# A change to a kernel

A Trainium2 kernel in raw Bass. Each change is traced through the code before it is run; then its result is given, and at the end why.

## The inputs

From the reference program:

~~~python
D_MODEL = 1024
BATCH = 1
SEQ = 512
DEPTH = 1
N_META = 16
RET_HEADS = 4
RET_QK_HEAD = 128
RET_V_HEAD = 256
RET_CHUNK = 128
ROPE_BASE = 10000.0
HY_WIDTH = D_MODEL
HY_SHORT_CONV = 3
HY_EMB_DIM = 33
HY_FILTER_ORDER = 64
HY_FAST_DECAY_PCT = 0.3
HY_SLOW_DECAY_PCT = 1.5
HY_DECAY_TARGET = 1e-2
N_EXPERTS = 16
EC_CAPACITY = 2
D_FF_EXPERT = 2 * D_MODEL
RMS_EPS = 1e-6
RET_QK_W = RET_HEADS * RET_QK_HEAD
RET_V_W = RET_HEADS * RET_V_HEAD
IN_SPLITS = (RET_QK_W, RET_QK_W, RET_V_W, RET_V_W, 3 * HY_WIDTH, D_MODEL, D_MODEL)
IN_PROJ_W = sum(IN_SPLITS)
kernel_name = 'hybrid_retention_hyena_ecmoe_encoder'
_drawn_inputs = setup_inputs
def setup_inputs(seed: int = 0) -> dict:
    key = jax.random.key(seed)
    ks = iter(jax.random.split(key, 40))
    f32 = jnp.float32
    L = DEPTH
    def nrm(shape, scale):
        return jax.random.normal(next(ks), shape, f32) * scale
    hh = jnp.arange(RET_HEADS, dtype=f32)
    decay_base = jnp.log(2.0 ** (5.0 + hh) - 1.0)
    return {
        'x': nrm((BATCH, SEQ, D_MODEL), 1.0),
        'meta_tokens': nrm((N_META, D_MODEL), 1.0),
        'norm1_g': 1.0 + nrm((L, D_MODEL), 0.01),
        'w_in': nrm((L, D_MODEL, IN_PROJ_W), D_MODEL ** -0.5),
        'ret_decay_fwd': decay_base[None] + nrm((L, RET_HEADS), 0.1),
        'ret_decay_bwd': decay_base[None] + nrm((L, RET_HEADS), 0.1),
        'ret_head_norm_g': 1.0 + nrm((L, RET_V_W), 0.01),
        'w_ret_out': nrm((L, RET_V_W, D_MODEL), RET_V_W ** -0.5),
        'hy_conv_w': nrm((L, HY_SHORT_CONV, 3 * HY_WIDTH), HY_SHORT_CONV ** -0.5),
        'hy_conv_b': nrm((L, 3 * HY_WIDTH), 0.01),
        'hy_filt_w1': nrm((L, HY_EMB_DIM, HY_FILTER_ORDER), HY_EMB_DIM ** -0.5),
        'hy_filt_b1': nrm((L, HY_FILTER_ORDER), 0.01),
        'hy_filt_w2': nrm((L, HY_FILTER_ORDER, HY_FILTER_ORDER), HY_FILTER_ORDER ** -0.5),
        'hy_filt_b2': nrm((L, HY_FILTER_ORDER), 0.01),
        'hy_filt_w3': nrm((L, HY_FILTER_ORDER, HY_FILTER_ORDER), HY_FILTER_ORDER ** -0.5),
        'hy_filt_b3': nrm((L, HY_FILTER_ORDER), 0.01),
        'hy_filt_freq': 1.0 + nrm((L, HY_FILTER_ORDER), 0.01),
        'hy_filt_w4': nrm((L, HY_FILTER_ORDER, 2 * HY_WIDTH), 0.1 * HY_FILTER_ORDER ** -0.5),
        'hy_skip': nrm((L, HY_WIDTH), 1.0),
        'w_hy_out': nrm((L, HY_WIDTH, D_MODEL), HY_WIDTH ** -0.5),
        'w_o': nrm((L, D_MODEL, D_MODEL), D_MODEL ** -0.5),
        'norm2_g': 1.0 + nrm((L, D_MODEL), 0.01),
        'w_router': nrm((L, D_MODEL, N_EXPERTS), D_MODEL ** -0.5),
        'w_exp_gate': nrm((L, N_EXPERTS, D_MODEL, D_FF_EXPERT), D_MODEL ** -0.5),
        'w_exp_up': nrm((L, N_EXPERTS, D_MODEL, D_FF_EXPERT), D_MODEL ** -0.5),
        'w_exp_down': nrm((L, N_EXPERTS, D_FF_EXPERT, D_MODEL), D_FF_EXPERT ** -0.5),
        'final_norm_g': 1.0 + nrm((D_MODEL,), 0.01),
    }
def setup_inputs(seed=0):
    import zlib
    import numpy as np
    out = dict(_drawn_inputs(seed))
    spreads = {}
    factors = {'norm1_g': 4.359,
     'ret_head_norm_g': 64.0,
     'hy_conv_b': 5.168,
     'hy_filt_b1': 8.0,
     'hy_filt_b2': 8.0,
     'hy_filt_b3': 8.0,
     'hy_filt_freq': 8.0,
     'norm2_g': 40.832,
     'final_norm_g': 31.413}
    for name, (base, spread) in spreads.items():
        noise = np.random.default_rng([zlib.crc32(name.encode()), seed]).standard_normal(out[name].shape)
        drawn = base * np.exp(spread * noise) if base else spread * noise
        out[name] = __import__('jax').numpy.asarray(drawn.astype(out[name].dtype))
    for name, factor in factors.items():
        out[name] = (out[name] * factor).astype(out[name].dtype)
    return out
~~~

## The kernel

This version passes the check below. Parts that the changes do not touch are left out, as marked.

~~~python
from contextlib import ExitStack
import concourse.bass as bass
from concourse import mybir
F32 = mybir.dt.float32
F16 = mybir.dt.float16
BF16 = mybir.dt.bfloat16
U32 = mybir.dt.uint32
ALU = mybir.AluOpType
ACT = mybir.ActivationFunctionType
AX_X = mybir.AxisListType.X
D, SEQ, NMETA, HEADS, DK, DV = 1024, 512, 16, 4, 128, 256
T = SEQ + NMETA
E, FF = 16, 2048
CAP = 2 * T // E
ROUNDS = -(-CAP // 8)
EPS = 1e-6
KD = D // 128
TS = [(0, NMETA)] + [(NMETA + 128 * i, 128) for i in range(SEQ // 128)]
NT = len(TS)
HT = T // 2
KT = HT // 3
NK = T // KT
FS = [(0, 128), (128, 128), (256, 16), (272, 128), (400, 128)]
GF = 272
CUT = TS[3][0]
P0 = 512 - CUT
CW = 256
HALF = 512
UW = TS[-1][0] + T
U0 = TS[-1][0]
W_S = 2.0 ** 8
Z_S = 2.0 ** -2
F_S = 2.0 ** 6
G_S = 2.0 ** -8
YA_S = 2.0 ** -4
# ... lines 36 to 39 left out
TWO_PI = 6.283185307179586
PI_HI = 6.28125
# ... lines 42 to 48 stand in the diff
    for hf in range(2):
        for part in (1, 2, 0):
            out += [("w_in", 3072 + D * part + HALF * hf + CW * c) for c in range(2)]
# ... lines 52 to 64 left out
RING = 4
SLOTS = 6
# ... lines 67 to 83 stand in the diff
                if part == 2 and i == 0:
                    continue
# ... lines 86 to 137 left out
JOBS = job_list()
AT = {name: n for n, (name, _, _) in enumerate(JOBS)}
NJ = len(JOBS)
LAST_JOB = []
for _n in range(NCH):
# ... lines 143 to 152 left out
    elif _n < C_O:
        _g = "GA" if _n < C_B else "GB"
        _c, _o = divmod(_n - (C_A if _n < C_B else C_B), 2)
# ... lines 156 to 163 stand in the diff
        "dec_exp dec_ln dec_neg mask_arg mask_ready rot_mul rot_a rot_ready v_evac sc_ready sq_ready rms_root rms_inv "
        "silu_ready og_ready yain_prod yain_hi yain_split gate_ready mix_a mix_b mix_sum mix_hi mix_split h_add hh_hi hh_lo sq_part sq_sum lg_done ss_done ht_evac xr_ready "
        "rms2_root rms2_inv xn2_ready logits_in lg_sub lg_exp lg_aff work_in "
# ... lines 167 to 169 left out
def build(nc, A, out, xt_rows, xn2_rows, h_rows):
    ctx = ExitStack()
    with ctx:
        base = (nc.sbuf_base + 63) // 64 * 64
        SM, XN, YA, YB = 0, 4096, 4096 + 21120, 4096 + 2 * 21120
        RAW = YB + 16896
        SPL = RAW + 24576
        TOP = SPL + 24576
        END = TOP + 6 * 16384
        FREE = RAW + 2 * 16384
        ctx.enter_context(nc.sbuf_tensor("arena", [128, (END + base - nc.sbuf_base) // 4 + 8], F32))
        def sb(name, shape, dt, off):
            return nc.alloc_sbuf_tensor_at(name, shape, dt, offset=base + off)
        S = {n: ctx.enter_context(nc.semaphore("s_" + n)) for n in SEMS}
        raw_in = [ctx.enter_context(nc.semaphore(f"s_raw_in{i}")) for i in range(3)]
        slot_in = [ctx.enter_context(nc.semaphore(f"s_slot_in{i}")) for i in range(SLOTS)]
        x_in_k = [ctx.enter_context(nc.semaphore(f"s_x_tile{k}")) for k in range(NT)]
        h_store = [ctx.enter_context(nc.semaphore(f"s_h_store{i}")) for i in range(3)]
        x_store = [ctx.enter_context(nc.semaphore(f"s_x_store{i}")) for i in range(NT)]
# ... lines 189 to 195 stand in the diff
        ss = sb("ss", [128, 8], F32, SM + 2176)
        root = sb("root", [128, 8], F32, SM + 2208)
        rinv = sb("rinv", [128, 8], F32, SM + 2240)
        dec = sb("dec", [128, 32], F32, SM + 2272)
        rgs = sb("rgs", [128, 8], F32, SM + 2400)
# ... lines 201 to 208 left out
        xnt = sb("xnt", [128, KD, 2, T], F16, XN)
        g2f = sb("g2f", [128, KD], F32, SM + 4032)
        wrt = sb("wrt", [128, KD, E], F32, SM + 3328)
        wrs = sb("wrs", [128, 2, KD, E], F16, SM + 2816)
        xt = sb("xt", [128, KD, T], F32, YB)
        rb = sb("rb", [128, T], F32, TOP + 4288)
        diag = sb("diag", [128, T], F32, TOP + 6400)
        xs = [sb(f"xs{i}", [128, T], F32, TOP + 8512 + 2112 * i) for i in range(4)]
        warm = sb("warm", [1, 8], F32, SM + 4064)
        dft_g = sb("dft_g", [128, NK, 4, GF], F16, YA)
        dft_z = [sb("dft_zc", [128, 3, 2, T], F16, YA + 13056), sb("dft_zs", [128, 3, 2, T], F16, TOP + 82880)]
        yain = sb("yain", [128, KD, 2, T], F16, YA)
        ht = sb("ht", [128, KD, T], F32, YA)
# ... lines 222 to 229 stand in the diff
        zeo = sb("zeo", [128, 2, 4, HT], F32, YB + 8448)
        xcur = sb("xcur", [128, KD, 2, CAP], F16, YA)
        hidt = sb("hidt", [128, 2, 16 * CAP], F16, YA + 2112)
        sg = sb("sg", [128, 16 * CAP], F32, YA + 6336)
# ... lines 234 to 252 left out
        htok = sb("htok", [128, NT, D], F32, TOP + 16960)
        gsp = sb("gsp", [128, NT, 2, HALF], F32, TOP + 41536)
        psp = sb("psp", [128, NT, 4, HALF], F16, TOP + 41536)
        win = sb("win_t", [128, NK, HALF], F32, TOP + 41536)
        feat = sb("feat", [33, T], F32, TOP + 53824)
        fpar = sb("fpar", [64, N_FP], F32, TOP + 55936)
        hdn = sb("hdn", [64, T], F32, TOP + 62016)
        w4 = sb("w4", [64, 2 * D], F32, TOP + 64128)
# ... lines 261 to 268 stand in the diff
        rs = sb("rs", [128, HEADS, T], F32, TOP)
        cosT = sb("cosT", [128, T], F32, TOP + 16960)
# ... lines 271 to 281 left out
        def pair(n, a=0, b=1024, p=128):
            q = n % 4
            return ps_all[0:p, 1024 * q + a:1024 * q + b]
        def full(n, p0=0, p1=128):
            q = n % 4
            return ps_all[p0:p1, 1024 * q + P0:1024 * q + P0 + T]
# ... lines 288 to 307 left out
        def _(sp):
# ... lines 309 to 319 left out
            for n in range(NCH):
# ... lines 321 to 328 left out
                if n == 7:
                    sp.wait_ge(S["tile_done"], AT[("Y", 0, 3)] + 1)
                    sp.dma_start(win[:, :, :], A["c_win"][:, :, 1, :]).then_inc(S["win"], 16)
                if n == 12:
                    sp.wait_ge(S["tile_done"], AT[("Z", 1, NT - 1)] + 1)
# ... lines 334 to 339 stand in the diff
                    load_first(n - C_A - 1)
                if n == C_B + 2:
                    sp.wait_ge(S["tile_done"], AT[("YA", KD - 1)] + 1)
                    sp.wait_ge(S["xt_saved"], 16)
# ... lines 344 to 346 left out
            sp.wait_ge(S["tile_done"], AT[("WO", 3)] + 1)
# ... lines 348 to 350 left out
            sp.wait_ge(S["tile_done"], AT[("WO", KD - 1)] + 1)
# ... lines 352 to 368 left out
            for k in range(1, NT):
                sp.wait_ge(S["fin_ready"], k)
                sp.dma_start(out[0, 128 * (k - 1):128 * k, :], hfin[:, k - 1, :]).then_inc(S["out_stored"], 16)
            sp.wait_ge(S["out_stored"], 16 * (NT - 1))
# ... lines 373 to 378 stand in the diff
            pool.wait_ge(S["x_raw"], KD)
            pool.dma_start(xt_rows.rearrange("(k p) t -> p k t", p=128), xt[:, :, :]).then_inc(S["xt_saved"], 16)
            for hf in range(2):
                for k in range(NK):
                    for i, dst in enumerate((fp_, fm_)):
                        n = 2 * (hf * NK + k) + i
# ... lines 385 to 391 stand in the diff
                    pool.wait_ge(S["u_used"], 12 * hf + 4 + i + 1)
                    if hf:
                        pool.wait_ge(S["tile_done"], AT[("ZT", 0, 2)] + 1)
# ... lines 395 to 414 left out
                    pool.wait_ge(S["sq_sum"], j - 1)
                nc.gpsimd.tensor_tensor(sqa[:, :], sqa[:, :], sqt[:, :], ALU.add).then_inc(S["sq_sum"], 1)
# ... lines 417 to 429 stand in the diff
                if e:
                    pool.wait_ge(S["xe_done"], e)
                pool.indirect_dma_start(xg[:, :], None, xn2_rows[:, :],
# ... lines 433 to 449 left out
                    add_rows(e - 2)
            add_rows(E - 2)
# ... lines 452 to 463 stand in the diff
                act.wait_ge(raw_in[n % 3], 16 * (n // 3 + 1))
# ... lines 465 to 488 stand in the diff
            def u_evac(u):
                hf, r = divmod(u, 12)
# ... lines 491 to 493 left out
                act.wait_ge(S["tile_done"], j + 1)
                if u >= 2:
                    act.wait_ge(S["u_used"], u - 1)
                nc.scalar.activation(upad[u % 2][:, 1:T + 1], full(j), ACT.Copy, scale=1.0 / W_S).then_inc(S["u_evac"], 1)
                nc.scalar.activation(acc[u % 2][:, :], full(j), ACT.Identity, scale=cw[:, ct:ct + 1],
                                     bias=par[:, C_CB + ct:C_CB + ct + 1]).then_inc(S["u_evac"], 1)
# ... lines 500 to 508 stand in the diff
            act.wait_ge(S["border"], 4)
            for hf in range(2):
                for part in range(3):
# ... lines 512 to 530 left out
                    if part == 1:
                        for g in range(4):
                            act.wait_ge(S["tile_done"], AT[("G", hf, g)] + 1)
# ... lines 534 to 538 left out
                        act.wait_ge(S["tile_done"], j + 1)
                        nc.scalar.activation(gsp[0:p, 2, :, :].rearrange("p a n -> p (a n)"), pair(j, p=p), ACT.Copy, scale=G_S).then_inc(S["g_mid"], 1)
                        for k in range(3):
                            j = AT[("ZT", hf, k)]
                            act.wait_ge(S["tile_done"], j + 1)
                            nc.scalar.activation(zt_t[0:KT, k, 0, :, :].rearrange("p a n -> p (a n)"), pair(j, p=KT), ACT.Copy,
                                                 scale=Z_S).then_inc(S["zt_hi"], 1)
# ... lines 546 to 566 left out
                    act.wait_ge(S["tile_done"], j + 1)
                    nc.scalar.activation(v[0:p, k, CW * c:CW * c + CW], pair(j, 0, CW, p), ACT.Copy, scale=1.0 / W_S).then_inc(S["v_evac"], 1)
            for hh in range(HEADS):
                for j2 in range(2):
                    j = AT[("O", hh, j2)]
                    act.wait_ge(S["tile_done"], j + 1)
                    if hh:
                        act.wait_ge(S["tile_done"], AT[("N", hh - 1)] + 1)
                    nc.scalar.activation(qk[:, hh + 4 * j2, :], full(j), ACT.Copy).then_inc(S["sq_ready"], 1)
# ... lines 576 to 582 stand in the diff
                    act.wait_ge(S["tile_done"], AT[("GR", j)] + 1)
                    if j >= 2:
# ... lines 585 to 591 left out
                    act.wait_ge(S["tile_done"], AT[("GA", j)] + 1)
# ... lines 593 to 599 left out
                    act.wait_ge(S["tile_done"], AT[("GB", j)] + 1)
# ... lines 601 to 615 left out
            def high_first(c):
                act.wait_ge(slot_in[c % SLOTS], 16 * (c // SLOTS + 1))
                if c >= RING:
                    act.wait_ge(S["chunk_used"], c - RING + 1)
                nc.scalar.activation(wh[c % RING][:, :], slot[c % SLOTS][:, :], ACT.Copy, scale=W_S).then_inc(S["w_hi"], 1)
            def high(e, c):
                act.wait_ge(slot_in[(c + 2) % SLOTS], e * 32 + 16 * ((c + 2) // SLOTS))
                act.wait_ge(S["chunk_used"], e * MOE_CH + c - RING - 3)
                nc.scalar.activation(wh[c % RING][:, :], slot[(c + 2) % SLOTS][:, :], ACT.Copy, scale=W_S).then_inc(S["w_hi"], 1)
# ... lines 625 to 635 left out
            act.wait_ge(S["tile_done"], AT[("GB", KD - 1)] + 1)
            high_first(0)
            for j in range(KD):
                if j == 1:
                    raw_hi(C_O + 3)
                if j == 2:
                    act.wait_ge(S["tile_done"], AT[("YB", KD - 1)] + 1)
                    high_first(1)
# ... lines 644 to 652 stand in the diff
                nc.scalar.activation(hsp[j % 2][:, 0, :], ht[:, j, :], ACT.Copy).then_inc(S["hh_hi"], 1)
                if j >= 2:
                    act.wait_ge(S["sq_sum"], j - 1)
                nc.scalar.activation((sqt if j else sqa)[:, :], ht[:, j, :], ACT.Square).then_inc(S["sq_part"], 1)
            act.wait_ge(S["warm"], 1)
            nc.scalar.activation(warm[:, :], ones[0:1, 0:8], ACT.Sqrt).then_inc(S["warm"], 1)
            def rows_out(i):
# ... lines 660 to 698 stand in the diff
                        hidt_high(e - 1, hidt)
                if not last:
                    evac_x(e + 1)
# ... lines 702 to 713 left out
            for k in range(1, NT):
                act.wait_ge(h_back[k - 1], 16)
                if k > 1:
                    act.wait_ge(S["fin_sq"], k - 1)
                else:
# ... lines 719 to 725 stand in the diff
            def link(ins):
                chain[0] += 1
                ins.then_inc(S["chain"], 1)
                dve.wait_ge(S["chain"], chain[0])
            def raw_lo(n):
                if n >= NCH:
                    return
# ... lines 733 to 759 stand in the diff
                link(nc.vector.scalar_tensor_tensor(farg[:, :], frnd[:, :], -PI_HI, farg[:, :], ALU.mult, ALU.add))
                link(nc.vector.scalar_tensor_tensor(farg[:, :], frnd[:, :], -PI_LO, farg[:, :], ALU.mult, ALU.add))
# ... lines 762 to 778 stand in the diff
                hf, r = divmod(u, 12)
# ... lines 780 to 807 left out
            def window(hf, k):
                n, j = hf * NK + k, AT[("FL", hf, k)]
                dve.wait_ge(S["tile_done"], j + 1)
# ... lines 811 to 814 left out
                for i in range(2):
                    t = tmp[2 * (k % 2) + i]
                    ins = nc.vector.tensor_tensor(t[0:KT, :], pair(j, 512 * i, 512 * i + 512, KT), win[0:KT, k, :], ALU.mult)
# ... lines 818 to 823 left out
            for hf in range(2):
                for part in range(3):
# ... lines 826 to 841 left out
                    if part == 1:
                        for g in range(4):
# ... lines 844 to 847 left out
                            if a == 0:
                                ins = nc.vector.scalar_tensor_tensor(gsp[:, 3 + part_, a, :], pair(j, 0, 512), G_S, odd, ALU.mult, ALU.subtract)
                            else:
                                ins = nc.vector.scalar_tensor_tensor(gsp[:, 3 + part_, a, :], pair(j, 0, 512), -G_S, odd, ALU.mult, ALU.add)
# ... lines 852 to 862 left out
                        for f in range(NT):
                            p, n, j = FS[f][1], hf * NT + f, AT[("Z", hf, f)]
                            tz = tmz[4 * (f % 2):4 * (f % 2) + 4]
                            dve.wait_ge(S["tile_done"], j + 1)
                            if f >= 2:
                                dve.wait_ge(S["p_lo"], 2 * n - 2)
                            for t, (a, b) in enumerate(((0, 0), (1, 1), (0, 1), (1, 0))):
                                ins = nc.vector.tensor_tensor(tz[t][0:p, :], pair(j, 512 * a, 512 * a + 512, p), gsp[0:p, f, b, :], ALU.mult)
# ... lines 871 to 876 left out
                        for i in range(4):
                            j = AT[("Y", hf, i)]
                            dve.wait_ge(S["tile_done"], j + 1)
# ... lines 880 to 883 left out
                            nc.vector.scalar_tensor_tensor(early, pair(j, 512, 512 + HT), -y_s, early, ALU.mult, ALU.add).then_inc(S["y_done"], 1)
            dve.wait_ge(S["dec_ln"], 1)
            link(nc.vector.tensor_scalar(dec[:, 16:20], dec[:, 8:12], -1.0, None, ALU.mult))
# ... lines 887 to 892 stand in the diff
            link(nc.vector.tensor_copy(wrs[:, 0, :, :], wrt[:, :, :]))
            nc.vector.tensor_tensor(wrs[:, 1, :, :], wrt[:, :, :], wrs[:, 0, :, :], ALU.subtract).then_inc(S["wr_ready"], 1)
            for i in range(8):
                j = AT[("QK", i)]
                dve.wait_ge(S["tile_done"], j + 1)
# ... lines 898 to 925 left out
                    dve.wait_ge(S["tile_done"], j + 1)
# ... lines 927 to 945 left out
                    dve.wait_ge(S["tile_done"], AT[("YA", j)] + 1)
                    dve.wait_ge(S["gate_ready"], j + 1)
                    nc.vector.scalar_tensor_tensor(mix32[:, j, :], full(AT[("YA", j)]), MIX_S / (W_S * YA_S), sgt[j % 2][:, :],
                                                   ALU.mult, ALU.mult).then_inc(S["mix_a"], 1)
# ... lines 950 to 953 left out
                    dve.wait_ge(S["tile_done"], AT[("YB", j)] + 1)
# ... lines 955 to 963 left out
            def low_first(c):
                dve.wait_ge(S["w_hi"], c + 1)
                nc.vector.scalar_tensor_tensor(wl[c % RING][:, :], slot[c % SLOTS][:, :], W_S, wh[c % RING][:, :],
                                               ALU.mult, ALU.subtract).then_inc(S["w_lo"], 1)
# ... lines 968 to 970 left out
            for j in range(KD):
                dve.wait_ge(S["tile_done"], AT[("WO", j)] + 1)
                nc.vector.scalar_tensor_tensor(ht[:, j, :], full(j % 3), 1.0 / (W_S * MIX_S), ht[:, j, :], ALU.mult, ALU.add).then_inc(S["h_add"], 1)
                dve.wait_ge(S["hh_hi"], j + 1)
# ... lines 975 to 982 stand in the diff
            dve.wait_ge(S["rms2_root"], 2)
            nc.vector.reciprocal(rinv[:, 1:NT], root[:, 1:NT]).then_inc(S["rms2_inv"], 1)
            nc.vector.reciprocal(rinv[0:NMETA, 0:1], root[0:NMETA, 0:1]).then_inc(S["rms2_inv"], 1)
# ... lines 986 to 1001 left out
            dve.wait_ge(S["tile_done"], j + 1)
# ... lines 1003 to 1013 left out
            dve.wait_ge(S["tile_done"], j + 1)
# ... lines 1015 to 1021 left out
            def low(e, c):
                dve.wait_ge(S["w_hi"], e * MOE_CH + c - 3)
                nc.vector.scalar_tensor_tensor(wl[c % RING][:, :], slot[(c + 2) % SLOTS][:, :], W_S, wh[c % RING][:, :],
                                               ALU.mult, ALU.subtract).then_inc(S["w_lo"], 1)
            def gated(done, freed):
                dve.wait_ge(S["chunk_used"], done)
                dve.wait_ge(S["psum_free"], freed)
                for b in range(BANKS):
                    nc.vector.scalar_tensor_tensor(span_of(hid, b), bank_of(b), HID_S / W_S, span_of(sg, b), ALU.mult, ALU.mult).then_inc(S["psum_free"], 1)
            def hidt_low(e, dst):
# ... lines 1032 to 1052 stand in the diff
            dve.wait_ge(S["gf_row"], 16)
            for k in range(1, NT):
                dve.wait_ge(S["fin_root"], k)
# ... lines 1056 to 1059 left out
        def _(pe):
            def begin(name):
                n = AT[name]
                if n >= 4:
                    _, sem, count = JOBS[n - 4]
                    pe.wait_ge(S[sem], count)
                return n
            def end(ins):
                ins.then_inc(S["tile_done"], 1)
            def wide(n, p, terms, before=lambda i: None):
                for i, (l, r) in enumerate(terms):
                    before(i)
                    for a, b, c in ((0, CUT, P0), (CUT, T, 512)):
                        last = nc.tensor.matmul(pair(n, c, c + b - a, p), l, r[:, a:b],
                                                start=i == 0, stop=i == len(terms) - 1)
                return last
# ... lines 1076 to 1083 left out
            def tokens(n, c, k, src):
                s0, p = TS[k]
# ... lines 1086 to 1091 left out
                return last
            def chunk(c):
# ... lines 1094 to 1114 stand in the diff
                    if k == NT - 1:
# ... lines 1116 to 1134 stand in the diff
                    pe.wait_ge(S["x_hi"], j + 1)
                    if j % 2:
                        pe.wait_ge(S["x_lo_d"], j // 2 + 1)
                    else:
                        pe.wait_ge(S["x_lo_p"], j // 2 + 1)
# ... lines 1140 to 1145 stand in the diff
                else:
                    end(project(n, c, i % 2, xnt))
# ... lines 1148 to 1276 left out
            def logits(j):
                pe.wait_ge(S["hh_hi"], j + 1)
                pe.wait_ge(S["hh_lo"], j + 1)
                for k in ROWS:
                    s0, p = TS[k]
# ... lines 1282 to 1287 left out
            def token_rows(i, js):
                s0, p = TS[ROWS[i]]
# ... lines 1290 to 1306 left out
            for k in ROWS:
                s0, p = TS[k]
# ... lines 1309 to 1333 left out
            def project_x(q, freed):
                i = q % RING
                for kk in range(2):
                    k = 2 * q + kk
                    for t in range(16):
# ... lines 1339 to 1342 left out
                        at = tile_at(t)
# ... lines 1344 to 1372 left out
            def moe(e, second, last):
                with pe.Fori(0, 2) as i:
                    x_there(e)
                    for q in range(4):
                        split_there(e * MOE_CH + i * 4 + q - 3)
                        project_x(q, e * 2 * BANKS + i * BANKS - 2)
                if not last:
                    gather(e + 1)
                if not second:
                    pe.wait_ge(S["ye_ready"], e - 1)
                pe.wait_ge(S["hidt_hi"], e)
                pe.wait_ge(S["hidt_lo"], e)
                for q in range(4):
                    split_there(e * MOE_CH + q + 5)
                    down(q, hidt, 3072)
# ... lines 1388 to 1396 left out
def shape_tables():
# ... lines 1398 to 1408 left out
        for k, (s0, p) in enumerate(spans):
# ... lines 1410 to 1426 left out
    fa = ((f32(2 * np.pi) * t / f32(T))[:, None] * fr[None, :]).astype(f32).astype(np.float64)
    feat = np.concatenate([tn[:, None], np.cos(fa), -np.sin(fa)], 1).astype(f32)[order].T
    half = DK // 2
# ... lines 1430 to 1443 stand in the diff
    }
def kernel(**inputs):
    import numpy as np
# ... lines 1447 to 1453 left out
    p_par = np.concatenate(
# ... lines 1455 to 1461 left out
    p_filt = np.concatenate([w1, a["hy_filt_w2"][0], a["hy_filt_w3"][0]]
# ... lines 1463 to 1466 left out
    arrays.update(p_par=p_par, p_filt=p_filt)
# ... lines 1468 to 1475 left out
    xn2_rows = nc.dram_tensor("xn2_rows", (T, D), F32, kind="Internal").ap()
    h_rows = nc.dram_tensor("h_rows", (T, D), F32, kind="Internal").ap()
# ... lines 1478 to 1480 left out
~~~

## The check

Each version is built for the chip and then run in the instruction-level simulator with its race detector on. The run must end, and the outputs must be finite and agree with the reference within bounds. A version can fail by a data race, a semaphore race, a deadlock, NaN or inf, wrong values, a read of memory that it has not written, or a refusal by the build. The simulator fills memory that was never written with NaN and refuses most reads of bytes that still belong to an earlier tile.

## Change 1, to the kernel above

~~~diff
--- before.py
+++ after.py
@@ -42,7 +42,6 @@
 PI_LO = TWO_PI - PI_HI
 PI_IN = 3.1415925
 C_G1, C_RG, C_CW, C_CB, C_SK, C_DF, C_DB, C_WR, N_PAR = 0, 8, 16, 88, 112, 120, 124, 128, 256
-C_TOK, C_EPS, N_CON = 0, 5, 8
 F_W1, F_W2, F_W3, F_B, F_FQ, N_FP = 0, 64, 128, 192, 195, 196
 def chunk_list():
     out = []
@@ -67,17 +66,16 @@
 BANKS = 3
 TIL = 6
 ROWS = (1, 2, 3, 4, 0)
+SQ_ACT, SQ_DVE = (0, 1, 3), (2, 4)
 FL_AT = ((0, 1, 2), (3, 4, 5), (), ())
 def job_list():
     jobs = []
     def add(name, sem, count):
         jobs.append((name, sem, count))
     u = 0
+    add(("H", 0), "filt_arg", 1)
     for j in range(KD):
         add(("X", j), "x_scaled", j + 1)
-        if j == 2:
-            add(("RB",), "rb_ready", 1)
-    add(("H", 0), "filt_arg", 1)
     for hf in range(2):
         for part in range(3):
             for i in range(4):
@@ -156,8 +154,8 @@
         LAST_JOB.append(AT[(("YA" if _n < C_B else "YB") if _o else _g, 2 * _c + 1)])
     else:
         LAST_JOB.append(AT[("WO", 2 * (_n - C_O) + 1)])
-SEMS = ("consts filt_params dft_fwd dft_inv win tables w4_in xt_saved x_again g2_row gf_row out_stored "
-        "ones_set warm rms1_sq rms1_root rms1_inv x_raw rb_ready x_scaled x_hi x_lo_d x_lo_p border conv_w wr_ready "
+SEMS = ("ident_in consts g2_in rb_done filt_params dft_fwd dft_inv win tables w4_in xt_saved x_again g2_row gf_row out_stored "
+        "sq_dve ones_set eps_set warm rms1_sq rms1_root rms1_inv x_raw rb_ready x_scaled x_hi x_lo_d x_lo_p border conv_w wr_ready "
         "raw_hi raw_lo tile_done filt_arg filt_red sin_ready "
         "u_evac u_step u_used w4_ready filt_win filt_hi filt_lo g_odd g_fold g_mid z_fold zt_hi zt_split "
         "z_skip z_mul p_sub p_sum p_hi p_lo y_done yb_prod yb_hi yb_split "
@@ -189,7 +187,7 @@
         h_back = [ctx.enter_context(nc.semaphore(f"s_h_back{k}")) for k in range(NT - 1)]
         ps_all = ctx.enter_context(nc.psum_tensor("ps_all", [128, 4096], F32))
         par = sb("par", [128, N_PAR], F32, SM)
-        con = sb("con", [128, N_CON], F32, SM + 1024)
+        eps = sb("eps", [128, 1], F32, SM + 1024)
         ident = sb("ident", [128, 128], F32, SM + 1056)
         ones = sb("ones", [128, 128], F32, SM + 1568)
         cw = sb("cw", [128, 24], F32, SM + 2080)
@@ -222,8 +220,8 @@
         sqa = sb("sqa", [128, T], F32, YA + 16896)
         sqt = sb("sqt", [128, T], F32, YA + 16896 + 2112)
         hsp = [sb(f"hsp{i}", [128, 2, T], F16, XN + 16384 + 2112 * i) for i in range(2)]
-        hb = [sb(f"hb{i}", [128, D], F32, FREE + 4096 * i) for i in range(2)]
-        xb = [sb("xb0", [128, D], F32, FREE + 12288), sb("xb1", [128, D], F32, YA + 16896)]
+        hb = [sb(f"hb{i}", [128, D], F32, at) for i, at in enumerate([RAW + 16384 + 4096 * q for q in range(4)] + [FREE])]
+        xb = [sb(f"xb{i}", [128, D], F32, at) for i, at in enumerate((FREE + 4096, FREE + 12288, YA + 16896))]
         g2b = sb("g2b", [128, D], F32, FREE + 8192)
         work = sb("work", [E, T], F32, XN + 16384)
         ybin = sb("ybin", [128, KD, 2, T], F16, YB)
@@ -261,8 +259,9 @@
         dft_y = sb("dft_y", [128, NT, 4, HT], F16, TOP + 72320)
         tmp = [sb(f"tmp{i}", [128, HALF], F32, TOP + 89344 + 2048 * i) for i in range(4)]
         tmz = tmp + [sb(f"tmz{i}", [128, HALF], F32, TOP + 29248 + 2048 * i) for i in range(4)]
-        farg = sb("farg", [64, T], F32, TOP + 89344)
-        frnd = sb("frnd", [64, T], F32, TOP + 89344 + 2112)
+        farg = sb("farg", [64, T], F32, TOP + 93440)
+        frnd = sb("frnd", [64, T], F32, TOP + 95552)
+        junkd = sb("junkd", [128, D], F32, TOP + 8512)
         junk = sb("junk", [128, D], F32, TOP + 89344 + 4224 - 4224)
         rot = [sb(f"rot{i}", [128, T], F32, TOP + 8512 + 2112 * i) for i in range(2)]
         sqb = sb("sqb", [128, 2, T], F32, TOP + 12736)
@@ -334,6 +333,7 @@
                     sp.dma_start(cosT[:, :], A["c_cos"]).then_inc(S["tables"], 16)
                     sp.dma_start(sinT[:, :], A["c_sin"]).then_inc(S["tables"], 16)
                     sp.dma_start(utab[:, :], A["c_u"]).then_inc(S["tables"], 16)
+                    sp.dma_start(g2f[:, :], A["p_par"][:, N_PAR:N_PAR + KD]).then_inc(S["g2_in"], 16)
                 if n >= C_A + 1 and n < C_A + 5:
                     if n == C_A + 1:
                         sp.wait_ge(S["yain_split"], KD)
@@ -373,6 +373,7 @@
         @block.gpsimd
         def _(pool):
             nc.gpsimd.memset(ones[:, :], 1.0).then_inc(S["ones_set"], 1)
+            nc.gpsimd.memset(eps[:, :], EPS).then_inc(S["eps_set"], 1)
             for j in range(0, KD, 2):
                 pool.wait_ge(S["x_hi"], j + 1)
                 nc.gpsimd.tensor_tensor(xnt[:, j, 1, :], xs[j % 4][:, :], xnt[:, j, 0, :], ALU.subtract).then_inc(S["x_lo_p"], 1)
@@ -385,7 +386,7 @@
                         pool.wait_ge(S["filt_hi"], n + 1)
                         nc.gpsimd.tensor_tensor(dst[0:KT, k, 1, :], tmp[2 * (k % 2) + i][0:KT, :], dst[0:KT, k, 0, :],
                                                 ALU.subtract).then_inc(S["filt_lo"], 1)
-                pool.wait_ge(S["consts"], 64)
+                pool.wait_ge(S["consts"], 16)
                 pool.wait_ge(S["xt_saved"], 16)
                 for i in range(4):
                     c = C_SK + 4 * hf + i
@@ -417,13 +418,11 @@
             pool.wait_ge(S["g2_row"], 16)
             for i, k in enumerate(ROWS):
                 s0, p = TS[k]
-                pool.wait_ge(S["ht_evac"], i + 1)
-                pool.dma_start(h_rows[s0:s0 + p, :], hb[i % 2][0:p, :]).then_inc(h_store[i] if i < 3 else S["rows_landed"], 16)
                 pool.wait_ge(S["xr_ready"], i + 1)
-                nc.gpsimd.tensor_tensor(xb[i % 2][0:p, :], xb[i % 2][0:p, :], g2b[0:p, :], ALU.mult).then_inc(S["xn2_ready"], 1)
+                nc.gpsimd.tensor_tensor(xb[i % 3][0:p, :], xb[i % 3][0:p, :], g2b[0:p, :], ALU.mult).then_inc(S["xn2_ready"], 1)
                 pool.wait_ge(S["xn2_ready"], i + 1)
-                pool.dma_start(xn2_rows[s0:s0 + p, :], xb[i % 2][0:p, :]).then_inc(x_store[i], 16)
-            for i in (0, 2, 4):
+                pool.dma_start(xn2_rows[s0:s0 + p, :], xb[i % 3][0:p, :]).then_inc(x_store[i], 16)
+            for i in range(NT):
                 pool.wait_ge(x_store[i], 16)
             pool.dma_start(gfb[:, :], A["final_norm_g"].partition_broadcast(128)).then_inc(S["gf_row"], 16)
             def fetch(e):
@@ -452,12 +451,10 @@
             add_rows(E - 1)
         @block.scalar
         def _(act):
+            act.dma_start(ident[:, :], A["c_ident"]).then_inc(S["ident_in"], 16)
+            act.dma_start(fpar[:, :], A["p_filt"]).then_inc(S["filt_params"], 16)
+            act.dma_start(feat[:, :], A["c_feat"]).then_inc(S["filt_params"], 16)
             act.dma_start(par[:, :], A["p_par"][:, 0:N_PAR]).then_inc(S["consts"], 16)
-            act.dma_start(con[:, :], A["c_con"]).then_inc(S["consts"], 16)
-            act.dma_start(ident[:, :], A["c_ident"]).then_inc(S["consts"], 16)
-            act.dma_start(g2f[:, :], A["p_par"][:, N_PAR:N_PAR + KD]).then_inc(S["consts"], 16)
-            act.dma_start(feat[:, :], A["c_feat"]).then_inc(S["filt_params"], 16)
-            act.dma_start(fpar[:, :], A["p_filt"]).then_inc(S["filt_params"], 16)
             def raw_hi(n):
                 if n >= NCH:
                     return
@@ -465,24 +462,25 @@
                 if n >= 3:
                     act.wait_ge(S["tile_done"], LAST_JOB[n - 3] + 1)
                 nc.scalar.activation(wsp[n % 3][:, 0, :, :], raw[n % 3][:, :, :], ACT.Copy, scale=W_S).then_inc(S["raw_hi"], 1)
-            eps = con[:, C_EPS:C_EPS + 1]
             act.wait_ge(S["ones_set"], 1)
             nc.scalar.activation(warm[:, :], ones[0:1, 0:8], ACT.Sqrt).then_inc(S["warm"], 1)
-            act.wait_ge(S["consts"], 64)
-            for k, (_, p) in enumerate(TS):
+            for i, k in enumerate(SQ_ACT):
+                p = TS[k][1]
                 act.wait_ge(x_in_k[k], 16)
-                if k:
-                    act.wait_ge(S["rms1_sq"], k)
+                if i:
+                    act.wait_ge(S["rms1_sq"], i)
                 nc.scalar.activation(junk[0:p, :], htok[0:p, k, :], ACT.Square, accum_out=ss[0:p, k:k + 1]).then_inc(S["rms1_sq"], 1)
-            act.wait_ge(S["rms1_sq"], NT)
-            nc.scalar.activation(root[:, 1:NT], ss[:, 1:NT], ACT.Sqrt, bias=eps, scale=1.0 / D).then_inc(S["rms1_root"], 1)
-            nc.scalar.activation(root[0:NMETA, 0:1], ss[0:NMETA, 0:1], ACT.Sqrt, bias=eps[0:NMETA, :], scale=1.0 / D).then_inc(S["rms1_root"], 1)
+            act.wait_ge(S["rms1_sq"], len(SQ_ACT))
+            act.wait_ge(S["sq_dve"], len(SQ_DVE))
+            act.wait_ge(S["eps_set"], 1)
+            nc.scalar.activation(root[:, 1:NT], ss[:, 1:NT], ACT.Sqrt, bias=eps[:, 0:1], scale=1.0 / D).then_inc(S["rms1_root"], 1)
+            nc.scalar.activation(root[0:NMETA, 0:1], ss[0:NMETA, 0:1], ACT.Sqrt, bias=eps[0:NMETA, 0:1], scale=1.0 / D).then_inc(S["rms1_root"], 1)
             for j in range(3):
                 act.wait_ge(S["tile_done"], AT[("X", j)] + 1)
                 nc.scalar.activation(xt[:, j, :], full(AT[("X", j)]), ACT.Copy).then_inc(S["x_raw"], 1)
-            act.wait_ge(S["tile_done"], AT[("RB",)] + 1)
-            nc.scalar.activation(rb[:, :], full(AT[("RB",)]), ACT.Copy).then_inc(S["rb_ready"], 1)
             raw_hi(0)
+            act.wait_ge(S["rb_done"], 1)
+            nc.scalar.activation(rb[:, :], full(AT[("H", 0)]), ACT.Copy).then_inc(S["rb_ready"], 1)
             def sine(l):
                 act.wait_ge(S["filt_red"], l + 1)
                 nc.scalar.activation(hdn[:, :], farg[:, :], ACT.Sin).then_inc(S["sin_ready"], 1)
@@ -500,9 +498,9 @@
             for j in range(KD):
                 act.wait_ge(S["x_scaled"], j + 1)
                 nc.scalar.activation(xnt[:, j, 0, :], xs[j % 4][:, :], ACT.Copy).then_inc(S["x_hi"], 1)
-                if j < KD - 3:
-                    act.wait_ge(S["tile_done"], AT[("X", j + 3)] + 1)
-                    nc.scalar.activation(xt[:, j + 3, :], full(AT[("X", j + 3)]), ACT.Copy).then_inc(S["x_raw"], 1)
+                if 1 <= j < KD - 2:
+                    act.wait_ge(S["tile_done"], AT[("X", j + 2)] + 1)
+                    nc.scalar.activation(xt[:, j + 2, :], full(AT[("X", j + 2)]), ACT.Copy).then_inc(S["x_raw"], 1)
             raw_hi(1)
             sine(0)
             act.wait_ge(S["conv_w"], 1)
@@ -576,7 +574,7 @@
                     nc.scalar.activation(sqb[:, j2, :], full(j), ACT.Square).then_inc(S["sq_ready"], 1)
                 j = AT[("N", hh)]
                 act.wait_ge(S["tile_done"], j + 1)
-                nc.scalar.activation(rs[:, hh, :], full(j), ACT.Sqrt, scale=1.0 / DV, bias=eps).then_inc(S["rms_root"], 1)
+                nc.scalar.activation(rs[:, hh, :], full(j), ACT.Sqrt, scale=1.0 / DV, bias=eps[:, 0:1]).then_inc(S["rms_root"], 1)
             for c in range(4):
                 raw_hi(C_GR + 2 + c)
                 for j in (2 * c, 2 * c + 1):
@@ -644,9 +642,6 @@
                 if j == 4:
                     act.wait_ge(S["raw_lo"], C_O + 4)
                     high_first(2)
-                if j == 6:
-                    act.wait_ge(S["tile_done"], AT[("WO", 5)] + 1)
-                    high_first(3)
                 act.wait_ge(S["h_add"], j + 1)
                 if j >= 2:
                     act.wait_ge(S["lg_done"], j - 1)
@@ -660,39 +655,50 @@
                 k = ROWS[i]
                 p = TS[k][1]
                 act.wait_ge(S["tile_done"], AT[("HT", k)] + 1)
-                if i >= 2:
-                    act.wait_ge(h_store[i - 2], 16)
-                nc.scalar.activation(hb[i % 2][0:p, :], pair((2 + i) % 3, p=p), ACT.Copy).then_inc(S["ht_evac"], 1)
+                nc.scalar.activation(hb[i][0:p, :], pair((2 + i) % 3, p=p), ACT.Copy).then_inc(S["ht_evac"], 1)
+            def store_rows(i):
+                s0, p = TS[ROWS[i]]
+                act.wait_ge(S["ht_evac"], i + 1)
+                act.dma_start(h_rows[s0:s0 + p, :], hb[i][0:p, :]).then_inc(h_store[i] if i < 3 else S["rows_landed"], 16)
             def normed_out(i):
                 k = ROWS[i]
                 p = TS[k][1]
-                if i >= 2:
-                    act.wait_ge(x_store[i - 2], 16)
-                nc.scalar.activation(xb[i % 2][0:p, :], pair((2 + i) % 3, p=p), ACT.Copy, scale=rinv[0:p, k:k + 1]).then_inc(S["xr_ready"], 1)
+                if i >= 3:
+                    act.wait_ge(x_store[i - 3], 16)
+                nc.scalar.activation(xb[i % 3][0:p, :], pair((2 + i) % 3, p=p), ACT.Copy, scale=rinv[0:p, k:k + 1]).then_inc(S["xr_ready"], 1)
             rows_out(0)
             act.wait_ge(S["ss_done"], 1)
-            nc.scalar.activation(root[:, 1:NT], ps_all[:, 3585:3584 + NT], ACT.Sqrt, bias=eps, scale=1.0 / D).then_inc(S["rms2_root"], 1)
-            nc.scalar.activation(root[0:NMETA, 0:1], ps_all[0:NMETA, 3584:3585], ACT.Sqrt, bias=eps[0:NMETA, :], scale=1.0 / D).then_inc(S["rms2_root"], 1)
+            nc.scalar.activation(root[:, 1:NT], ps_all[:, 3585:3584 + NT], ACT.Sqrt, bias=eps[:, 0:1], scale=1.0 / D).then_inc(S["rms2_root"], 1)
+            nc.scalar.activation(root[0:NMETA, 0:1], ps_all[0:NMETA, 3584:3585], ACT.Sqrt, bias=eps[0:NMETA, 0:1], scale=1.0 / D).then_inc(S["rms2_root"], 1)
             act.wait_ge(S["warm"], 2)
             nc.scalar.activation(warm[:, :], ones[0:1, 0:8], ACT.Exp).then_inc(S["warm"], 1)
             act.wait_ge(S["lg_sub"], 1)
             nc.scalar.activation(lgs[:, :, :], lgs[:, :, :], ACT.Exp).then_inc(S["lg_exp"], 1)
             act.wait_ge(S["rms2_inv"], 2)
             normed_out(0)
+            store_rows(0)
             for i in range(1, NT):
                 rows_out(i)
                 normed_out(i)
+                store_rows(i)
+            for i in range(3):
+                act.wait_ge(h_store[i], 16)
+            act.wait_ge(S["rows_landed"], 32)
+            high_first(3)
             evac_x(0)
             for c in range(4, 8):
                 if c == 7:
                     silu(4)
                 high_first(c)
+            high(1, 0)
+            high(1, 1)
             evac_x(1)
             def moe(e, second, last):
                 for c in range(MOE_CH):
                     if c == 7:
                         silu(e * MOE_CH)
-                    high(e, c)
+                    if not second or c > 1:
+                        high(e, c)
                     if c == 3:
                         if not second:
                             ye_out(e - 2, e * MOE_CH - 4, 3072)
@@ -719,7 +725,7 @@
                     act.wait_ge(S["chunk_used"], E * MOE_CH)
                 nc.scalar.activation(junk2[:, :], hfin[:, k - 1, :], ACT.Square, accum_out=ss[:, k:k + 1]).then_inc(S["fin_sq"], 1)
                 act.wait_ge(S["fin_sq"], k)
-                nc.scalar.activation(root[:, k:k + 1], ss[:, k:k + 1], ACT.Sqrt, bias=eps, scale=1.0 / D).then_inc(S["fin_root"], 1)
+                nc.scalar.activation(root[:, k:k + 1], ss[:, k:k + 1], ACT.Sqrt, bias=eps[:, 0:1], scale=1.0 / D).then_inc(S["fin_root"], 1)
         @block.vector
         def _(dve):
             chain = [0]
@@ -733,27 +739,37 @@
                 dve.wait_ge(S["raw_hi"], n + 1)
                 nc.vector.scalar_tensor_tensor(wsp[n % 3][:, 1, :, :], raw[n % 3][:, :, :], W_S, wsp[n % 3][:, 0, :, :],
                                                ALU.mult, ALU.subtract).then_inc(S["raw_lo"], 1)
+            def filt_in(l):
+                j = AT[("H", l)]
+                dve.wait_ge(S["tile_done"], j + 1)
+                fq, b = fpar[:, F_FQ:F_FQ + 1], fpar[:, F_B + l:F_B + l + 1]
+                if l == 0:
+                    dve.wait_ge(S["filt_params"], 32)
+                else:
+                    dve.wait_ge(S["sin_ready"], l)
+                nc.vector.tensor_scalar(farg[:, :], full(j, 0, 64), b, fq, ALU.add, ALU.mult).then_inc(S["filt_arg"], 1)
             for i in range(2):
                 nc.vector.memset(upad[i][:, 0:1], 0.0).then_inc(S["border"], 1)
                 nc.vector.memset(upad[i][:, T + 1:T + 2], 0.0).then_inc(S["border"], 1)
-            dve.wait_ge(S["consts"], 64)
-            nc.vector.tensor_scalar(cw[:, :], par[:, C_CW + 24:C_CW + 48], 1.0 / W_S, None, ALU.mult).then_inc(S["conv_w"], 1)
-            link(nc.vector.tensor_scalar(rgs[:, :], par[:, C_RG:C_RG + 8], YA_S, None, ALU.mult))
+            for i, k in enumerate(SQ_DVE):
+                p = TS[k][1]
+                dve.wait_ge(x_in_k[k], 16)
+                if i:
+                    dve.wait_ge(S["sq_dve"], i)
+                nc.vector.scalar_tensor_tensor(junkd[0:p, :], htok[0:p, k, :], 1.0, htok[0:p, k, :], ALU.mult, ALU.mult,
+                                               accum_out=ss[0:p, k:k + 1]).then_inc(S["sq_dve"], 1)
+            filt_in(0)
             dve.wait_ge(S["rms1_root"], 2)
             link(nc.vector.reciprocal(rinv[:, 1:NT], root[:, 1:NT]))
             link(nc.vector.reciprocal(rinv[0:NMETA, 0:1], root[0:NMETA, 0:1]))
             for k, (s0, p) in enumerate(TS):
                 nc.vector.tensor_scalar(diag[0:p, s0:s0 + p], ident[0:p, 0:p], rinv[0:p, k:k + 1], None, ALU.mult).then_inc(S["rms1_inv"], 1)
+            dve.wait_ge(S["consts"], 16)
+            nc.vector.tensor_scalar(cw[:, :], par[:, C_CW + 24:C_CW + 48], 1.0 / W_S, None, ALU.mult).then_inc(S["conv_w"], 1)
+            link(nc.vector.tensor_scalar(rgs[:, :], par[:, C_RG:C_RG + 8], YA_S, None, ALU.mult))
             def filt_arg(l):
-                j = AT[("H", l)]
-                dve.wait_ge(S["tile_done"], j + 1)
-                fq, b = fpar[:, F_FQ:F_FQ + 1], fpar[:, F_B + l:F_B + l + 1]
-                if l == 0:
-                    dve.wait_ge(S["filt_params"], 32)
-                    dve.wait_ge(S["rms1_sq"], NT)
-                else:
-                    dve.wait_ge(S["sin_ready"], l)
-                nc.vector.tensor_scalar(farg[:, :], full(j, 0, 64), b, fq, ALU.add, ALU.mult).then_inc(S["filt_arg"], 1)
+                if l:
+                    filt_in(l)
                 dve.wait_ge(S["filt_arg"], l + 1)
                 link(nc.vector.tensor_scalar(frnd[:, :], farg[:, :], 1.0 / TWO_PI, MAGIC, ALU.mult, ALU.add))
                 link(nc.vector.tensor_scalar(frnd[:, :], frnd[:, :], MAGIC, None, ALU.subtract))
@@ -762,17 +778,22 @@
                 nc.vector.tensor_scalar(farg[:, :], farg[:, :], PI_IN, -PI_IN, ALU.min, ALU.max).then_inc(S["filt_red"], 1)
             raw_lo(0)
             dve.wait_ge(S["rb_ready"], 1)
+            def x_low(j):
+                dve.wait_ge(S["x_hi"], j + 1)
+                nc.vector.tensor_tensor(xnt[:, j, 1, :], xs[j % 4][:, :], xnt[:, j, 0, :], ALU.subtract).then_inc(S["x_lo_d"], 1)
             for j in range(KD):
                 dve.wait_ge(S["tile_done"], AT[("X", j)] + 1)
                 if j >= 4:
                     dve.wait_ge(S["x_hi"], j - 3)
                     if j % 2 == 0:
                         dve.wait_ge(S["x_lo_p"], j // 2 - 1)
+                if j == 0:
+                    dve.wait_ge(S["consts"], 16)
                 nc.vector.scalar_tensor_tensor(xs[j % 4][:, :], full(AT[("X", j)]), par[:, C_G1 + j:C_G1 + j + 1], rb[:, :],
                                                ALU.mult, ALU.mult).then_inc(S["x_scaled"], 1)
-                if j % 2:
-                    dve.wait_ge(S["x_hi"], j + 1)
-                    nc.vector.tensor_tensor(xnt[:, j, 1, :], xs[j % 4][:, :], xnt[:, j, 0, :], ALU.subtract).then_inc(S["x_lo_d"], 1)
+                if j and j % 2 == 0:
+                    x_low(j - 1)
+            x_low(KD - 1)
             filt_arg(0)
             raw_lo(1)
             def taps(u):
@@ -887,6 +908,7 @@
             dve.wait_ge(S["tables"], 48)
             dve.wait_ge(S["tile_done"], AT[("Y", 1, 3)] + 1)
             raw_lo(C_Q + 2)
+            dve.wait_ge(S["g2_in"], 16)
             link(nc.vector.tensor_tensor(wrt[:, :, :], par[:, C_WR:C_WR + KD * E].rearrange("p (k e) -> p k e", k=KD),
                                          g2f[:, :].unsqueeze(2).to_broadcast([128, KD, E]), ALU.mult))
             link(nc.vector.tensor_scalar(wrt[:, :, :], wrt[:, :, :], W_S, None, ALU.mult))
@@ -975,8 +997,8 @@
                 nc.vector.tensor_tensor(hsp[j % 2][:, 1, :], ht[:, j, :], hsp[j % 2][:, 0, :], ALU.subtract).then_inc(S["hh_lo"], 1)
                 if j == 1:
                     raw_lo(C_O + 3)
-                if j in (1, 3, 4, 5):
-                    low_first((1, 3, 4, 5).index(j))
+                if j in (1, 3, 4):
+                    low_first((1, 3, 4).index(j))
             dve.wait_ge(S["sq_part"], KD)
             dve.wait_ge(S["sq_sum"], KD - 2)
             nc.vector.tensor_tensor(sqa[:, :], sqa[:, :], sqt[:, :], ALU.add).then_inc(S["sq_sum"], 1)
@@ -1032,21 +1054,24 @@
                 dve.wait_ge(S["hidt_hi"], e + 1)
                 nc.vector.tensor_tensor(dst[:, 1, :], hid[:, :], dst[:, 0, :], ALU.subtract).then_inc(S["hidt_lo"], 1)
             split_x(0)
-            for c in range(4, 8):
+            for c in range(3, 8):
                 low_first(c)
+            low(1, 0)
             gated(8, BANKS)
             split_x(1)
-            def moe(e, last):
+            def moe(e, first, last):
                 for c in range(MOE_CH):
-                    low(e, c)
+                    if c or not first:
+                        low(e, c)
                     if c == 3:
                         hidt_low(e - 1, hidt)
                 gated(e * MOE_CH + 4, e * 2 * BANKS + BANKS)
                 if not last:
                     split_x(e + 1)
-            with dve.Fori(1, E - 1) as e:
-                moe(e, False)
-            moe(E - 1, True)
+            moe(1, True, False)
+            with dve.Fori(2, E - 1) as e:
+                moe(e, False, False)
+            moe(E - 1, False, True)
             hidt_low(E - 1, hidt_end)
             for c in range(4):
                 low(E, c)
@@ -1094,21 +1119,20 @@
                 pe.wait_ge(S["raw_lo"], c + 1)
                 pe.wait_ge(S["raw_hi"], c + 1)
             def filt(l):
-                if l == 0:
-                    pe.wait_ge(S["filt_params"], 32)
-                    pe.wait_ge(S["x_raw"], 5)
-                    n = begin(("H", 0))
-                    end(wide(n, 64, [(fpar[0:33, F_W1:F_W1 + 64], feat[:, :])]))
-                else:
+                if l:
                     pe.wait_ge(S["sin_ready"], l)
                     n = begin(("H", l))
                     f = (F_W1, F_W2, F_W3)[l]
                     end(wide(n, 64, [(fpar[:, f:f + 64], hdn[:, :])]))
-            pe.wait_ge(S["consts"], 64)
+            pe.wait_ge(S["ident_in"], 16)
             def columns(n, j, k):
                 s0, p = TS[k]
                 return nc.tensor.transpose(pair(n, P0 + s0, P0 + s0 + p), htok[0:p, k, 128 * j:128 * j + 128], ident[0:p, 0:p])
             for k in range(NT):
+                if k == NT - 1:
+                    h0 = AT[("H", 0)]
+                    pe.wait_ge(S["filt_params"], 32)
+                    end(wide(h0, 64, [(fpar[0:33, F_W1:F_W1 + 64], feat[:, :])]))
                 pe.wait_ge(x_in_k[k], 16)
                 for j in range(3):
                     last = columns(AT[("X", j)], j, k)
@@ -1116,19 +1140,19 @@
                         end(last)
             pe.wait_ge(S["ones_set"], 1)
             pe.wait_ge(S["rms1_inv"], NT)
-            n = begin(("RB",))
+            pe.wait_ge(S["filt_arg"], 1)
             for k, (s0, p) in enumerate(TS):
-                last = nc.tensor.matmul(pair(n, P0 + s0, P0 + s0 + p), ones[0:p, :], diag[0:p, s0:s0 + p], start=True, stop=True)
-            end(last)
+                last = nc.tensor.matmul(pair(h0, P0 + s0, P0 + s0 + p), ones[0:p, :], diag[0:p, s0:s0 + p], start=True, stop=True)
+            last.then_inc(S["rb_done"], 1)
             for j in range(3, KD):
-                if j != 6:
-                    pe.wait_ge(S["x_raw"], j - 2 if j < 6 else 4)
+                if j == 3:
+                    pe.wait_ge(S["rb_ready"], 1)
+                else:
+                    pe.wait_ge(S["x_raw"], j - 3)
                 n = begin(("X", j))
                 for k in range(NT):
                     last = columns(n, j, k)
                 end(last)
-            filt(0)
-            pe.wait_ge(S["x_raw"], KD)
             def x_there(i):
                 if i % 3 == 0:
                     j = i // 3
@@ -1140,6 +1164,8 @@
             def u_job(hf, part, i):
                 c = 6 * hf + 2 * part + i // 2
                 chunk(c)
+                if hf == 0 and part == 0:
+                    pe.wait_ge(S["x_raw"], 5 + i)
                 n = begin(("U", hf, part, i))
                 if c == 0 and i == 0:
                     end(project(n, c, i % 2, xnt, x_there))
@@ -1430,14 +1456,10 @@
     inv_f = (10000.0 ** (-(np.arange(half, dtype=f32) / f32(half)).astype(np.float64))).astype(f32)
     ra = (t[:, None] * inv_f[None, :]).astype(f32).astype(np.float64).T
     cos, sin = np.cos(ra) / W_S, np.sin(ra) / W_S
-    con = np.zeros((128, N_CON), f32)
-    for k, (s0, p) in enumerate(TS):
-        con[:, C_TOK + k] = s0 + np.arange(128)
-    con[:, C_EPS] = EPS
     return {
         "c_dft_g": fwd_g, "c_dft_z": fwd_z, "c_dft_y": inv,
         "c_win": rows(wnd.reshape(T, 2, HALF)[order], times),
-        "c_feat": feat, "c_con": con, "c_ident": np.eye(128, dtype=f32),
+        "c_feat": feat, "c_ident": np.eye(128, dtype=f32),
         "c_cos": np.concatenate([cos, cos]).astype(f32),
         "c_sin": np.concatenate([sin, -sin]).astype(f32),
         "c_u": (np.arange(UW)[None, :] - U0 - np.arange(128)[:, None]).astype(f32),
~~~

### Trace

1. The diff, in order.
- `C_TOK, C_EPS, N_CON` go. `SQ_ACT`/`SQ_DVE` come. `H0` becomes job 0, X0..X7 become 1..8, and `RB` is dropped, so U0 is job 9 instead of 10.
- New semaphores: `ident_in g2_in rb_done sq_dve eps_set`. `con` becomes `eps`.
- `hb` has five buffers, `xb` three. `farg`/`frnd` move and `junkd` is new.
- SP loads `g2f` late. Pool sets `eps`, waits `consts` 16, stops storing `h_rows`, and waits on every `x_store`.
- ACT has a new DMA order, three squares, an `rb` copy from job 0's banks, shifted `x_raw` copies, its own `h_rows` stores, `high_first(3)` later, and `high(1,0)`, `high(1,1)` earlier.
- DVE gets `filt_in`, two squares, a delayed `x_low`, and reordered `low` calls. PE gets early H0, RB in H0's banks, and per-U `x_raw` waits. Host code drops `c_con`.

2. Does `tile_done` keep its numbering? At k=4 PE ends H0 (count 1), then X0, X1, X2 (2, 3, 4). RB increments only `rb_done`. X3 ends at 5 = `AT`+1, and X7 at 9. The numbering matches the new list.

3. PSUM pairs at the start: H0 q0, X0 q1, X1 q2, X2 q3, X3 q0, X4 q1, X5 q2, X6 q3, X7 q0, U0 q1. RB writes q0 after `pe.wait_ge(S["filt_arg"], 1)`, so DVE's read of H0 is over. ACT copies after `rb_done`. X3 waits `rb_ready` 1. X4 waits `x_scaled` 1 and `x_raw` 1, and X7 waits `x_scaled` 4 and `x_raw` 4. U0 waits `x_scaled` 5 and `x_raw` 5, which is X4 copied. U2 (q0, X7) waits `x_raw` 7 and stands behind H1's wait for `sin_ready` 1, which follows ACT's copy of X7. The RB pieces break at column 512, since P0+272=512, so no matmul crosses a bank. Each bank is covered.

4. Does the X loop deadlock? ACT at j=1 waits for X3, which needs `rb_ready`, issued earlier. At j=2 it waits for X4 (`x_scaled` 1), and at j=5 for X7 (`x_scaled` 4, `x_raw` 4), with six scaled tiles already waited for. DVE at j=2 runs `x_low(1)`, needing `x_hi` 2, which follows `x_scaled` 2. At j=4 it needs `x_hi` 1 and `x_lo_p` 1. At j=5 `xs[1]` is rewritten after `x_hi` 2, and `x_low(3)`'s wait for `x_hi` 4 at j=4, which follows `x_scaled` 4, puts it behind `x_low(1)`. At j=7 `xs[3]` follows `x_low(3)` and `x_hi` 4. The last `x_low(7)` makes `x_lo_d` 4, as `x_there` asks. No cycle and no unordered reuse.

5. Moved waits. DVE reads `ident` for `diag` with no wait on `ident_in`. Is that a race? `filt_in(0)` waits `tile_done` 1. H0 stands behind `pe.wait_ge(S["ident_in"], 16)` on PE, so the landing precedes the read. `par` on ACT is first read after `conv_w`, which follows DVE's `consts` wait. DVE has a `consts` wait before `cw` and at x j=0, and Pool before the skip. `fpar` is waited for by both PE and DVE. `g2f` is followed by `g2_in` 16 before the `wrt` multiply, and SP issues it beside the tables DVE already awaits.

6. Squares. `ss` columns 0,1,3 come from ACT and 2,4 from DVE. ACT waits `rms1_sq` 3 and `sq_dve` 2 before `root`, and `eps_set` before the bias. `junkd` spans TOP+8512..12608, inside the `xs` span, and `xs` is written only after `rms1_root` 2, hence after `sq_dve` 2. The new `accum_out` on a `scalar_tensor_tensor` must sum. The Trainium skill's VectorE page speaks of accumulator outputs but does not say what reduction this one applies. The operands share a quadrant, so that page's mismatched-quadrant hazard does not arise.

7. `farg` now fills 93440..95552 and `frnd` 95552..97664, under the 98304 top. ACT's `junk` ends at 93440 exactly, so the early `filt_in(0)` does not touch it. `tmp[2]` and `tmp[3]` overlap `farg`, but `window` waits for FL tiles, which need `hdn` after the last sine, which is the last reader of `farg`.

8. The shift by one job rotates every `full(AT)` pair, uniformly. WO uses fixed `full(j % 3)`. Could its first write hit a pair still read, because `begin` covers job n-4 only? The PE lines for WO are left out. Its product contracts over all eight mix tiles, so waits on them may cover the evacuations, but those waits are not printed. This stays an unseen exposure.

9. `hb0`..`hb3` fill RAW+16384..32768, and `hb4` FREE..+4096. `xb0` is FREE+4096, `g2b` FREE+8192, `xb1` FREE+12288 up to TOP. These do not overlap. The first `hb` write waits for an HT tile, after all WO, so raw and split chunks are dead. The area looks like ring entry 3, and `high_first(3)` now waits `h_store` 0..2 and `rows_landed` 32. `low_first(3)` waits `w_hi` 4. Each store follows its `ht_evac`, so the ACT-issued DMA reads finished bytes. `xb[0]` at i=3 waits `x_store[0]`, and `xb[1]` at i=4 waits `x_store[1]`.

10. Does Pool's accumulation into `h_rows` still follow the first stores? ACT waits for all five before `evac_x(0)`, and every later ye row derives from ACT work behind it. The adds follow. `rows_landed` 32 needs both late stores, and no add can supply it early.

11. Does delaying chunk 3 block ACT? `normed_out(3)` needs Pool's store, which needs `g2_row`. Chunk 3's split frees slot 3 only for chunk 9. No printed SP wait couples it to `g2_row`; SP's lines there are left out.

12. Early `high(1,0)`: `slot_in[2]` needs 32, `chunk_used` 12-7=5. Global chunk 8 uses ring 0, last used by chunk 4, so 5 is right. `high(1,1)` needs 6. PE's chunks 4 and 5 need `silu(4)`, issued before `high_first(7)`, and not `evac_x(1)`. DVE `low(1,0)` waits `w_hi` 9, ahead of `gated(8, 3)`, which `high(1,0)` does not need. ACT `moe` skips c 0 and 1 when `second`; DVE skips c=0 only for expert 1; `Fori(2, E-1)` then covers 2..14 and the last call 15. `w_hi` and `w_lo` counts stay in sequence.

13. Weighing: no printed line fails. The riskiest new access is PE's RB write over H0's banks, closed by `pe.wait_ge(S["filt_arg"], 1)`. The remaining exposures are the accumulator's reduction and the unseen WO waits. The forecast is a pass.

Verdict before the run: it passes the check (chance of passing: 82 in 100).

### Result

The version failed with a data race.

~~~text
PsumBankConflict: PSUM bank conflict (core 0): DVE READ(ps_all) and the earlier Activation READ(ps_all) both use PSUM bank 0, partitions 0-31, and nothing orders them: the earlier instruction is Activation instruction #18 and engine DVE is only synchronized with Activation instructions through #17.
Prior Instruction I-832 : ACT Activation wait:S[s_tile_done]>=5 out=[dt.float32@xt_71_set+1584:[[4224, 128], [1, 528]]] in=[dt.float32@ps_all_set+240:[[4096, 128], [1, 528]], 0, 1, 0] func=ActivationFunctionType.Copy  update:S[s_x_raw]++1
Current Instruction I-1800 : DVE TensorScalarPtr wait:S[s_tile_done]>=5 out=[dt.float32@xs3_77_set:[[528, 128], [1, 528]]] in=[dt.float32@ps_all_set+240:[[4096, 128], [1, 528]], dt.float32@par_49_set+3:[[256, 128], [1, 1]], dt.float32@rb_72_set:[[528, 128], [1, 528]]] op0=AluOpType.mult reverse0=False op1=AluOpType.mult reverse1=False apply_transpose=False is_tensor_scalar_addr=False is_scalar_tensor_tensor=True is_tensor_tensor_scan=False negate_second_output=False  update:S[s_x_scaled]++1
~~~

## Trying a fix

The message gives DVE's `x_scaled` read and Activation instruction #18, the `x_raw` copy to `xt+1584`, as reads of PSUM bank 0. Both wait `tile_done` 5, which is X3, and DVE is synchronized only through #17. In the kernel before, X3 was copied between `x_hi` 1 and `x_hi` 2, so DVE's wait for `x_hi` 2 at j=1 covered it. The shift to `j + 2` puts that copy after `x_hi` 2, while `x_low(1)` still waits only for 2. X4 to X7 are copied after `x_hi` 3 to 6, with 2, 4, 4 and 6 known to DVE, so all five pairs are open. A repair has to order each copy before DVE's read. Waiting for `x_raw` does this exactly and keeps the new ACT order and the delayed `x_low`.

~~~diff
--- before.py
+++ after.py
@@ -788,4 +788,6 @@
                     if j % 2 == 0:
                         dve.wait_ge(S["x_lo_p"], j // 2 - 1)
+                if j >= 3:
+                    dve.wait_ge(S["x_raw"], j + 1)
                 if j == 0:
                     dve.wait_ge(S["consts"], 16)
~~~

`x_raw` reaches `j + 1` only after ACT's copy of X tile j, so the reads of X3 to X7 become ordered; X0 to X2 are already behind `rb_ready`. The new risk is a cycle, but that copy needs only `x_scaled` j - 1, which DVE has issued, and PE needs `x_scaled` and `x_raw` of at most 4 for X7. A second fault hidden behind the first remains likelier, in the moved `hb` buffers or left-out waits. Chance of passing: 77 in 100.

The patched version stopped with an error in the simulator.

~~~text
RuntimeError: Attempt to update semaphore #215 s_rows_landed in software dma but it must start at 0 and instead its value is 32
~~~

### A second try, on top of the first

The run no longer reports the bank conflict of the first try; another fault that it hid now shows. The message says that a software DMA is to update `s_rows_landed`, which must start at 0 and already holds 32. The change moved all five `h_rows` stores to ACT, and stores 3 and 4 each add 16 to `rows_landed` from ACT's hardware queue. ACT even waits for that 32. The next update comes from a Pool DMA, likely an add in the left-out lines of `add_rows`. Before the change Pool issued both stores, so the count began in software DMAs. A new semaphore would take 32 from counts likely used in left-out waits. The repair therefore returns only stores 3 and 4 to Pool; stores 0 to 2 keep ACT and `h_store`.

~~~diff
--- before.py
+++ after.py
@@ -419,4 +419,7 @@
             for i, k in enumerate(ROWS):
                 s0, p = TS[k]
+                if i >= 3:
+                    pool.wait_ge(S["ht_evac"], i + 1)
+                    pool.dma_start(h_rows[s0:s0 + p, :], hb[i][0:p, :]).then_inc(S["rows_landed"], 16)
                 pool.wait_ge(S["xr_ready"], i + 1)
                 nc.gpsimd.tensor_tensor(xb[i % 3][0:p, :], xb[i % 3][0:p, :], g2b[0:p, :], ALU.mult).then_inc(S["xn2_ready"], 1)
@@ -660,5 +663,5 @@
                 s0, p = TS[ROWS[i]]
                 act.wait_ge(S["ht_evac"], i + 1)
-                act.dma_start(h_rows[s0:s0 + p, :], hb[i][0:p, :]).then_inc(h_store[i] if i < 3 else S["rows_landed"], 16)
+                act.dma_start(h_rows[s0:s0 + p, :], hb[i][0:p, :]).then_inc(h_store[i], 16)
             def normed_out(i):
                 k = ROWS[i]
@@ -681,5 +684,6 @@
                 rows_out(i)
                 normed_out(i)
-                store_rows(i)
+                if i < 3:
+                    store_rows(i)
             for i in range(3):
                 act.wait_ge(h_store[i], 16)
~~~

Every printed increment of `rows_landed` now comes from Pool, starting at 0, and the total before the adds stays 32. Pool's stores wait for `ht_evac` 4 and 5, and ACT reaches its wait for 32 only after issuing all five evacuations and `normed_out` calls, so no cycle appears. ACT still waits for `h_store` 0 to 2 before `high_first(3)`. What remains is a fault later in the expert phase or in left-out overlays. Chance of passing: 80 in 100.

The patched version passed the check.

The pass confirms the two repairs together in the simulator; the patched version was not run on a chip. They cure both faults: each X copy is ordered before DVE's read, and `rows_landed` starts in Pool's DMAs. Given up are DVE's freedom to read X3 to X7 first and ACT's stores 3 and 4. The first try's sentence that a repair has to order each copy before DVE's read is too strict, since either order of the two reads would do: in ACT's loop a wait for `x_scaled` j + 3 before the copy of tile j + 2 would put DVE's read first. That variant was not run. The updating add and the left-out waits were guessed.

## Why change 1 failed

The first deciding rule comes from the message and the Trainium skill's PSUM page: two engines on one bank and quadrant at the same time collide, reads against reads included. Before the change ACT's copy of tile j+3 stood right behind its `x_hi` increment j+1, early enough for the waits in DVE's odd iterations. A wait on another ACT instruction covered the copies only by their place in ACT's queue.

The second rule comes from the second message and the skill's DMA page: a semaphore that a software DMA updates has to be 0 at its first use by one, and the message holds to this even where hardware DMAs have used the semaphore before. Here the count that ACT's hardware-queue stores left stood in the way of a software DMA. Before the change every printed increment of `rows_landed` was Pool's.

On a chip, overlapping reads raise `PSUM_COLLISION` and can return wrong data.

The trace in hindsight. Step 3 went wrong, and steps 4 and 10 stopped short. Step 3 tested only whether PE could overwrite a pair still being read, and its close, "Each bank is covered", is false if it speaks for every pair of accesses to a bank. Step 4's close, "No cycle and no unordered reuse", holds for cycles and `xs` reuse and says nothing of read against read. It was assumed that two readers of one tile need no order between them, and the pairing of ACT's copy with DVE's scale was never tested.

Step 10 rightly found that the adds follow the stores, but asked only about order and count. It did not ask which kind of queue makes the first increment of `rows_landed`, although step 9 calls the stores ACT-issued.

Step 8 is also wrong that the shift rotates every pair uniformly, though nothing failed by it: X0 to X2 move up by one job, X3 to X7 keep jobs 4 to 8, and only the jobs from U0 on all move down by one.

Step 13's "no printed line fails" falls with both faults. The exposures that it kept did not fail: the patched version keeps the shift of step 8 and the `accum_out` squares, and it passed the check.

To carry over. When a change moves a PSUM evacuation or a wait on one of two engines that read the same tile, pair every read with the other engine's read of that bank and quadrant, and check that one of the two is ordered before the other: the semaphore value waited for must be one that is reached only after the first read. Read against read counts as a conflict. When it moves a DMA to another engine, check also that its semaphore still holds 0 when the first software DMA updates it.
